# A change to a kernel

A Trainium2 kernel in raw Bass. Each change is traced through the code before it is run; then its result is given, and at the end why.

## The inputs

From the reference program:

~~~python
D_MODEL = 1024
BATCH = 1
SEQ = 256
DEPTH = 2
EPS = 1e-6
GLA_HEADS = 4
GLA_DK = 128
GLA_DV = 256
GLA_GATE_RANK = 16
GLA_GATE_TAU = 16.0
GLA_CHUNK = 64
GLA_PROJ = GLA_HEADS * (2 * GLA_DK + 2 * GLA_DV) + GLA_GATE_RANK
SWA_HEADS = 16
SWA_KV_HEADS = 4
SWA_GROUP = SWA_HEADS // SWA_KV_HEADS
SWA_HEAD_DIM = 64
SWA_WINDOW = 128
SWA_BLOCK = 128
ROT_DIM = SWA_HEAD_DIM // 4
ROPE_THETA = 500000.0
PEER_HEADS = 8
PEER_N_KEYS = 128
PEER_EXPERTS = PEER_N_KEYS * PEER_N_KEYS
PEER_TOPK = 16
PEER_QDIM = 256
PEER_BLOCK = 128
CHUNK = 64
Q_BLOCK = 128
D_FF = 4 * D_MODEL
A_HEADS = 4
A_DQK = 128
A_DV = D_MODEL // A_HEADS
B_HEADS = 8
B_NOPE = 128
B_ROPE = 64
B_VDIM = D_MODEL // B_HEADS
B_QLORA = 384
B_KVLORA = 256
ROPE_THETA_2 = 10000.0
N_A = DEPTH // 2
N_B = DEPTH - N_A
A_PROJ = A_HEADS * (2 * A_DQK + A_DV) + D_MODEL + 2 * A_HEADS
_drawn_inputs = setup_inputs
def setup_inputs(seed=0):
    out = dict(first_inputs(seed))
    for name, value in second_inputs(seed + 1).items():
        if name != "x":
            out[name + "_2"] = value
    return out
def setup_inputs(seed=0):
    import zlib
    import numpy as np
    out = dict(_drawn_inputs(seed))
    spreads = {}
    factors = {'norm_g': 3.314,
     'gla_b_g2': 4.359,
     'gla_norm_g': 7.062,
     'kv_mod_b': 6.407,
     'kv_norm_g': 8.0,
     'swa_sinks': 8.0,
     'mod_b_2': 2.682,
     'norm_g_2': 3.094,
     'a_head_norm_2': 8.0,
     'b_q_norm_2': 8.0,
     'kv_mod_b_2': 8.0,
     'kv_norm_2': 8.0,
     'kv_lora_norm_2': 8.0}
    for name, (base, spread) in spreads.items():
        noise = np.random.default_rng([zlib.crc32(name.encode()), seed]).standard_normal(out[name].shape)
        drawn = base * np.exp(spread * noise) if base else spread * noise
        out[name] = __import__('jax').numpy.asarray(drawn.astype(out[name].dtype))
    for name, factor in factors.items():
        out[name] = (out[name] * factor).astype(out[name].dtype)
    return out
~~~

## The kernel

This version passes the check below. Parts that the changes do not touch are left out, as marked.

~~~python
from contextlib import ExitStack
import numpy as np
import concourse.bass as bass
from concourse import mybir
from concourse.alu_op_type import AluOpType as ALU
ACT = mybir.ActivationFunctionType
AX = mybir.AxisListType.X
F32 = mybir.dt.float32
I32 = mybir.dt.int32
U32 = mybir.dt.uint32
F32R = mybir.dt.float32r
P = 128
D = 1024
DC = D // P
SEQ = 256
NT = SEQ // P
EPS = 1e-6
SLAB = 2048
RING = 2
BANK = 512
NEG = -1.0e30
H_GLA, DV = 4, 256
GATE_TAU = 16.0
CHUNK = 64
SWA_H, SWA_KV, SWA_D = 16, 4, 64
PEER_H, KEYS, TOPK = 8, 128, 16
N_EXP = KEYS * KEYS
HK = PEER_H * TOPK
LORA_Q, LORA_KV, NOPE, ROPE, MLA_H = 384, 256, 128, 64, 8
# ... lines 30 to 38 left out
START = {}
# ... lines 40 to 42 left out
    START[_name] = N_SLABS
# ... lines 44 to 49 left out
TILES = 128
TILE0 = {}
# ... lines 52 to 54 left out
        TILE0[_name] = _at
        _at += 2 * _n
STRIPS = 28
FIRST_STRIPS = 6
LOOP_STRIPS = 11
MOD1 = [0, 6]
KVMOD1 = 12
MOD2 = [14, 20]
KVMOD2 = 26
SH1, SC1, G1, SH2, SC2, G2 = range(6)
COLS = {}
N_COLS = 0
for _name, _n in [("c", 8), ("c2", 8), ("mod_b", STRIPS * 8), ("norm1", 32), ("kvn1", 8), ("fin", 8),
                  ("norm2", 64), ("kvn2", 8), ("b_g2", 4), ("qn", 3), ("kvl", 2), ("pos", 4)]:
    COLS[_name] = N_COLS
# ... lines 70 to 82 left out
def build(nc, io, marks):
    new_marks = {}
    with ExitStack() as ctx:
        def sb(name, shape, dt=F32):
            return ctx.enter_context(nc.sbuf_tensor(name, shape, dt))
        def sem(name):
            return ctx.enter_context(nc.semaphore(name))
# ... lines 90 to 93 left out
        gate = sb("gate", [P, KEYS * SEQ])
        ring = sb("ring", [P, RING, SLAB])
        small = sb("small", [P, 4224])
        cols = sb("cols", [P, N_COLS])
# ... lines 98 to 100 left out
        modc = sb("modc", [P, STRIPS, 8])
# ... lines 102 to 107 left out
        iota = sb("iota", [P, P])
        band = sb("band", [P, 2 * P])
        after = sb("after", [P, 2 * P])
# ... lines 111 to 114 left out
        ps = ctx.enter_context(nc.psum_tensor("ps", [P, 8, BANK], F32))
        pos_i = sb("pos_i", [P, 4], I32)
        q_i = sb("q_i", [P, NT * 40], I32)
        split_hi = sb("split_hi", [P, 2, D], F32R)
        split_lo = sb("split_lo", [P, 2, D], F32R)
# ... lines 120 to 123 left out
            hT_lo = scope.enter_context(nc.sbuf_tensor("hT_lo", [P, DC, SEQ], F32R))
            hT_hi = scope.enter_context(nc.sbuf_tensor("hT_hi", [P, DC, SEQ], F32R))
        mod_w = sb("mod_w", [P, 2, D])
        mod_acc = sb("mod_acc", [P, D])[:, :]
        gate_hi = sb("gate_hi", [P, 2, SEQ], F32R)
        gate_lo = sb("gate_lo", [P, 2, SEQ], F32R)
# ... lines 130 to 143 left out
        def bc(ap, *shape):
            return ap.to_broadcast([P, *shape])
        common = Area(gate)
# ... lines 147 to 150 left out
        LAYER = common.at
        vector_steps, scalar_steps, tensor_steps, gpsimd_steps = (
            sem("vector_steps"), sem("scalar_steps"), sem("tensor_steps"), sem("gpsimd_steps"))
# ... lines 154 to 160 stand in the diff
        sems = {"V": vector_steps, "A": scalar_steps, "T": tensor_steps, "G": gpsimd_steps, "S": slab_used, "L": lo_free}
        inputs_landed = sem("inputs_landed")
        gla_in_landed = sem("gla_inputs_landed")
        head_norm_landed = sem("head_norm_landed")
        first_mod_landed = [[sem(f"first_mod_landed_{q}{k}") for k in range(DC)] for q in ("scalar", "gpsimd")]
        first_mod_used = sem("first_mod_used")
        mod_landed = [sem("mod_landed0"), sem("mod_landed1")]
        mod_used = sem("mod_used")
        strip_added = sem("strip_added")
        strip_summed = sem("strip_summed")
        strip_stored = sem("strip_stored")
        u_drained = sem("u_drained")
        hot_rows, hot_cols = sem("hot_rows"), sem("hot_cols")
        hot_equal = sem("hot_equal")
        mlp_drained, mlp_squared, hid_made = sem("mlp_drained"), sem("mlp_squared"), sem("hid_made")
        routes_full = sem("routes_full")
        out_written = sem("out_written")
# ... lines 178 to 180 left out
            def step(self, mark=None):
                self.n += 1
                if mark:
                    new_marks[mark] = (self.key, self.n)
                return 1
            def wait_ge(self, semaphore, value):
                if self.seen.get(id(semaphore), 0) < value:
                    self.seen[id(semaphore)] = value
                    self.eng.wait_ge(semaphore, value)
        def when(mark):
            key, value = marks.get(mark, ("V", 1))
            return sems[key], value
# ... lines 193 to 196 left out
        def ps_reg(bank, col, n):
            return ps[:, bank, col:col + n]
# ... lines 199 to 220 left out
        mod_slots = [mod_w[:, k, :] for k in range(2)]
# ... lines 222 to 243 left out
        def first_mod_store(v, strips, bank):
            v.wait_ge(*when(f"first_strip{strips[1]}.sum"))
# ... lines 246 to 249 left out
        def strip_sum_tensor(acc, bank, at=0):
            for j in range(8):
                last = nc.tensor.matmul(ps[:, bank, at + j:at + j + 1], acc[:, j * P:(j + 1) * P], ones[:, 0:1],
                                        start=True, stop=True)
            return last
        def first_mod_tensor(t, strips, bank):
            for mark in free[bank]:
                t.wait_ge(*when(mark))
            for n, s in enumerate(strips):
                t.eng.wait_ge(first_mod_used, (s + 1) * DC)
# ... lines 260 to 287 stand in the diff
                v.wait_ge(vector_steps, v.n)
                nc.vector.tensor_tensor(diag, ident[:, :].unsqueeze(1).to_broadcast([P, 8, P]),
                                        source.unsqueeze(2).to_broadcast([P, 8, P]), ALU.mult) \
# ... lines 291 to 311 left out
        def stats_scalar(a, name, after, src=None, n=D, parts=NT):
# ... lines 313 to 359 left out
        def turned_vector(v, name, dst, mul=None, add=None, bank=0, chunks=DC, out=None):
# ... lines 361 to 372 left out
        def slab(t, s):
            for e in range(2):
                t.eng.wait_ge(slab_landed[s % RING][e], 16 * (s // RING + 1))
            return ring[:, s % RING, :]
        def gemm_T(t, name, weights, blocks, chunks, src, ready, bank=0, nbanks=4):
            per = min(blocks, 4 if chunks == 3 else SLAB // (chunks * P))
            for b in range(blocks):
# ... lines 380 to 385 left out
                for c in range(chunks):
                    for mark in ready(c):
                        t.wait_ge(*when(mark))
                    at = (b % per) * chunks * P + c * P
# ... lines 390 to 397 left out
        def gemm_M(t, name, weights, chunks, per, width, src, ready, bank=0):
# ... lines 399 to 403 left out
            for c in range(chunks):
# ... lines 405 to 408 left out
                for nb in range(nbs):
                    n = min(BANK, width - nb * BANK)
                    at = (c % per) * width + nb * BANK
# ... lines 412 to 422 left out
        def residual_vector(v, name, ready, bank=0, scale=None, returned=0):
            for i in range(NT):
                for nb in range(2):
                    b = bank + 2 * nb + i
                    cut = slice(nb * BANK, (nb + 1) * BANK)
# ... lines 428 to 599 left out
        def gla_scalar(a):
            for g in range(4):
                a.wait_ge(*when(f"gla_qk.full{g}"))
                dst = (q if g < 2 else k)[:, 2 * (g % 2):2 * (g % 2) + 2, :].rearrange("p a b -> p (a b)")
# ... lines 604 to 643 left out
        def gla_vector(v):
# ... lines 645 to 697 left out
            for n in range(NCH - 1):
                bk = 4 + 2 * (n % 2)
                v.wait_ge(*when(f"gla.kv{n}"))
                for h in range(H_GLA):
# ... lines 702 to 704 left out
                    else:
                        at = (n + 1) * CHUNK - 1
# ... lines 707 to 717 left out
            for i in range(NT):
                v.wait_ge(*when(f"gla.oc{i}0"))
                v.wait_ge(*when(f"gla.oc{i}1"))
                for h in range(H_GLA):
                    cut = slice(h * DV, (h + 1) * DV)
# ... lines 723 to 734 left out
        A = Area(small)
        e_sel = A.take(3, NT, HK)
        top_v = A.take(2 * PEER_H, TOPK)
        top_if = A.take(2 * PEER_H, TOPK)
# ... lines 739 to 743 left out
        c_pf = A.take(HK)
        match = A.take(4, TOPK, TOPK)
        s_left = cand2[:, 0:KEYS]
        assert A.at <= 4224
        B = Area(small)
        selT = B.take(3, SEQ)
        hot_c = [B.take(8, KEYS) for _ in range(2)]
        hot_r = [B.take(8, KEYS // 2) for _ in range(2)]
        assert B.at <= 4224
        def split_gemm_T(t, name, weights, blocks, hi, lo, nbanks=4):
# ... lines 754 to 776 left out
        def peer_score_tensor(t, l):
            split_gemm_T(t, f"pq{l}", f"peer_q{l}", 2 * PEER_H, hT_hi, hT_lo)
            for i in range(NT):
                for g in range(2 * PEER_H):
# ... lines 781 to 785 left out
                    ins = nc.tensor.matmul(ps[:, bk, (g % 4) * KEYS:(g % 4 + 1) * KEYS], peer_qT[:, g, i * P:(i + 1) * P],
# ... lines 787 to 789 left out
                        free[bk] = [f"sc{l}.out{i}{g // 4}"]
            for b in range(4):
                for mark in free[b]:
# ... lines 793 to 838 stand in the diff
                    for e in range(2):
# ... lines 840 to 859 stand in the diff
            a.wait_ge(x_kept, 16 * (l + 1))
            for c in range(DC):
                a.wait_ge(*when(f"n2_{l}.T{c}"))
                nc.scalar.activation(hT_hi[:, c, :], hT[:, c, :], ACT.Copy) \
                    .then_inc(scalar_steps, a.step(f"pq{l}.hi{c}"))
            for g in range(8):
                for e in range(2):
                    if g < 7:
                        split_hi_scalar(a, f"peer_q{l}", 0, g + 1, e)
                a.wait_ge(*when(f"pq{l}.full{g}"))
                nc.scalar.activation(peer_qT[:, 2 * g:2 * g + 2, :].rearrange("p a b -> p (a b)"),
                                     ps[:, g % 4, :], ACT.Copy).then_inc(scalar_steps, a.step(f"pq{l}.out{g}"))
            for i in range(NT):
                for g in range(4):
                    a.wait_ge(*when(f"sc{l}.full{i}{g}"))
                    nc.scalar.activation(scores[:, i, 4 * g:4 * g + 4, :].rearrange("p a b -> p (a b)"),
                                         ps[:, 4 + g, :], ACT.Copy).then_inc(scalar_steps, a.step(f"sc{l}.out{i}{g}"))
# ... lines 877 to 904 stand in the diff
            v.wait_ge(vector_steps, v.n)
            nc.vector.max_index(idx[:, 0:8], vals[:, 0:8], src).then_inc(vector_steps, v.step())
            nc.vector.match_replace(left, vals[:, 0:8], src, -3.0e38).then_inc(vector_steps, v.step())
# ... lines 908 to 911 left out
        def peer_choose_vector(v, l):
# ... lines 913 to 916 left out
            for i in range(NT):
# ... lines 918 to 922 left out
                nc.vector.tensor_copy(top_if, top_i).then_inc(vector_steps, v.step())
                for h in range(PEER_H):
# ... lines 925 to 931 left out
                    top16(v, cand, cand2, e_sel[:, 2, i, h * TOPK:(h + 1) * TOPK], c_i[:, h * TOPK:(h + 1) * TOPK])
                v.wait_ge(vector_steps, v.n)
                for part, (op, n) in enumerate(((ALU.logical_shift_right, 4), (ALU.bitwise_and, 15))):
                    nc.vector.tensor_scalar(c_part, c_i, n, None, op).then_inc(vector_steps, v.step())
                    v.wait_ge(vector_steps, v.n)
                    nc.vector.tensor_copy(c_pf, c_part).then_inc(vector_steps, v.step())
# ... lines 938 to 957 stand in the diff
                        v.wait_ge(vector_steps, v.n)
            w = e_sel[:, 2, :, :].rearrange("p t (h k) -> p (t h) k", k=TOPK)
            big = stat[:, 0:NT * PEER_H]
            nc.vector.tensor_copy(big.unsqueeze(2), w[:, :, 0:1]).then_inc(vector_steps, v.step())
            v.wait_ge(vector_steps, v.n)
            nc.vector.tensor_tensor(w, w, big.unsqueeze(2).to_broadcast([P, NT * PEER_H, TOPK]), ALU.subtract) \
                .then_inc(vector_steps, v.step(f"chosen{l}"))
            v.wait_ge(*when(f"weights{l}.exp"))
            nc.vector.tensor_reduce(big, w, AX, ALU.add).then_inc(vector_steps, v.step())
# ... lines 967 to 969 left out
            nc.vector.tensor_tensor(w, w, stat[:, 16:32].unsqueeze(2).to_broadcast([P, NT * PEER_H, TOPK]), ALU.mult) \
                .then_inc(vector_steps, v.step(f"weights{l}"))
            for i in range(NT):
# ... lines 973 to 975 left out
                nc.vector.tensor_copy(selT[:, :, i * P:(i + 1) * P],
                                      ps[:, 4 + i, 0:3 * P].rearrange("p (a b) -> p a b", a=3)) \
                    .then_inc(vector_steps, v.step(f"selT{l}"))
            v.wait_ge(vector_steps, v.n)
        def peer_turn_tensor(t, l):
            t.wait_ge(*when(f"weights{l}"))
            for i in range(NT):
                for mark in free[4 + i]:
                    t.wait_ge(*when(mark))
                for part in range(3):
                    ins = nc.tensor.transpose(ps[:, 4 + i, part * P:(part + 1) * P], e_sel[:, part, i, :], ident[:, :])
                ins.then_inc(tensor_steps, t.step(f"sel{l}.turned{i}"))
        GROUPS = SEQ // 8
        HALF = KEYS // 2
        def at(ap2d, i, step, off, n):
# ... lines 991 to 1055 stand in the diff
            t.eng.wait_ge(hot_cols, n_group + 1)
            t.eng.wait_ge(banks_free, n_group + 1)
            for n in range(8):
                ins = nc.tensor.matmul(ps[:, 5 + r % 2, n * HALF:(n + 1) * HALF], hot_c[r % 2][:, n, :],
                                       hot_r[r % 2][:, n, :], start=True, stop=True)
            ins.then_inc(routes_full, 1)
        def peer_out_tensor(t, l):
            t.eng.wait_ge(u_drained, (l + 1) * 68)
            for b in range(4):
                for n in range(4):
# ... lines 1066 to 1085 stand in the diff
                                                       start=False, stop=True, skip_group_check=True)
# ... lines 1087 to 1101 stand in the diff
            turn_name = f"peer{l}"
            for c in range(DC):
                b = 4 + 2 * (c // 4)
# ... lines 1105 to 1109 left out
                        ins.then_inc(tensor_steps, t.step(f"{turn_name}.back{2 * (c // 4) + i}"))
                        free[b + i] = [f"peer{l}.res.out{2 * (c // 4) + i}"]
            free[0] = free[1] = [f"peer{l}.y3"]
# ... lines 1113 to 1135 stand in the diff
                nc.scalar.activation(yT[:, 2 * b:2 * b + 2, :].rearrange("p a b -> p (a b)"), ps[:, b, :], ACT.Copy) \
                    .then_inc(scalar_steps, a.step(f"peer{l}.y{b}"))
        def peer_out_vector(v, l):
            v.eng.wait_ge(strip_stored, (l + 1) * LOOP_STRIPS)
            v.wait_ge(*when(f"peer{l}.full"))
            row_from_col(v, f"g2_{l}", modc[:, MOD1[l] + G2, :], 0, "V")
# ... lines 1142 to 1145 left out
        def double_norm_vector(v, name, gain, sc, sh, gain2, sc2, sh2, dst2):
# ... lines 1147 to 1149 left out
            nc.vector.scalar_tensor_tensor(out=scale_c[:, :], in0=modc[:, sc, :], scalar=1.0, in1=gain,
                                           op0=ALU.add, op1=ALU.mult).then_inc(vector_steps, v.step())
            nc.vector.scalar_tensor_tensor(out=scale_c2[:, :], in0=modc[:, sc2, :], scalar=1.0, in1=gain2,
                                           op0=ALU.add, op1=ALU.mult).then_inc(vector_steps, v.step())
# ... lines 1154 to 1240 left out
        def softmax_vector(v, at_, dst, scale, mask, sinks=None):
# ... lines 1242 to 1483 left out
        def mlstm_vector(v):
# ... lines 1485 to 1557 left out
            for i in range(NT):
                for h in range(H_GLA):
                    cut = slice(h * DV, (h + 1) * DV)
# ... lines 1561 to 1570 left out
        def mlp_tensor(t, l):
# ... lines 1572 to 1603 left out
            def step(i, first):
                for j in range(4):
                    t.eng.wait_ge(hid_made, i * 4 + (l * 16 + j + 1))
                    for e in range(2):
                        tile = TILE0[f"ffn2_{l}"] + 2 * j + e
                        c0 = 2 * j + e
                        t.eng.wait_ge(hi_made, i * 8 + (tile + 1))
                        for w, h in ((split_hi, hid_hi), (split_hi, hid_lo), (split_lo, hid_hi)):
                            if w is split_lo:
                                t.eng.wait_ge(lo_made, i * 8 + (tile + 1))
                            for nb in range(2):
                                for n in range(NT):
                                    src = h[:, 8 * i + c0, n * P:(n + 1) * P]
                                    ins = nc.tensor.matmul(ps[:, 4 + 2 * nb + n, :], src,
                                                           w[:, e, nb * BANK:(nb + 1) * BANK],
                                                           start=(first and c0 == 0 and h is hid_hi and w is split_hi),
                                                           stop=True, skip_group_check=True)
                                    if w is split_lo and nb == 0 and n == 0:
                                        ins.then_inc(hi_free, 1)
                        ins.then_inc(lo_free, 1)
# ... lines 1624 to 1628 left out
        def mlp_scalar(a, l, after_):
# ... lines 1630 to 1636 left out
            def drain(i, j):
                a.eng.wait_ge(lo_free, i * 8 + (TILE0[f"ffn1_{l}"] + 2 * j + 4))
                a.eng.wait_ge(hid_made, i * 4 + (l * 16 + j - 3))
                nc.scalar.activation(hid[:, j, :], ps[:, j, :], ACT.Relu).then_inc(mlp_drained, 1)
            def step(i):
                for j in range(4):
                    for e in range(2):
                        split_hi_scalar(a, f"ffn1_{l}", i, j, e)
                    if j:
                        drain(i, j - 1)
                    else:
                        drain(i - 1, 3)
# ... lines 1649 to 1815 left out
        def _(sp):
# ... lines 1817 to 1829 left out
            for k, (a, end, tiles) in enumerate(spans):
                for s in (a, a + 1):
                    for e in range(2):
                        if k:
                            before, _, tiles_before = spans[k - 1]
# ... lines 1835 to 1837 left out
                with sp.Fori(1, (end - a) // RING) as i:
                    for j in range(RING):
                        for e in range(2):
                            sp.wait_ge(*used_up(a, tiles, i * RING + (j - RING), e))
                            sp.dma_start(ring[:, (a + j) % RING, halves[e]],
                                         io["stream"][bass.ds(i * RING + (a + j), 1), :, halves[e]]
                                         .rearrange("a p n -> (a p) n")).then_inc(slab_landed[(a + j) % RING][e], 16)
                for s in range(a + (end - a) // RING * RING, end):
                    for e in range(2):
                        sp.wait_ge(*used_up(a, tiles, s - RING - a, e))
                        sp.dma_start(ring[:, s % RING, halves[e]], io["stream"][s, :, halves[e]]) \
                            .then_inc(slab_landed[s % RING][e], 16)
            key, n = marks.get("x.final", ("V", 1))
            sp.wait_ge(sems[key], n)
            sp.dma_start(io["out"], x[:, :, :]).then_inc(out_written, 16)
            sp.wait_ge(out_written, 16)
        @block.gpsimd
        def _(pool):
            g = Steps(pool, "G")
            constants_gpsimd(g)
            first_mod_loads(pool, range(2, FIRST_STRIPS))
            for free_at_first in (hi_free, lo_free, banks_free):
                pool.sem_inc(free_at_first, 2)
            for l in range(2):
                for i in range(NT):
# ... lines 1863 to 1871 stand in the diff
                pool.dma_start(x[:, :, :], io["x_kept"]).then_inc(x_back, 16)
            for name in ("ffn1_0", "ffn2_0", "ffn1_1", "ffn2_1"):
                split_lo_gpsimd(g, name, 0, 4)
        @block.scalar
        def _(act):
            a = Steps(act, "A")
            act.wait_ge(inputs_landed, ALL_INPUTS)
            nc.scalar.activation(c_act[:, :], cols[:, 0:16], ACT.Silu).then_inc(scalar_steps, a.step("c_act"))
# ... lines 1880 to 1916 left out
def pack(inputs):
    f = np.float32
    def T(w):
        k, n = w.shape
        b = w.reshape(k // P, P, n // P, P).transpose(2, 1, 0, 3).reshape(n // P, P, -1)
        per = 4 if k == LORA_Q else SLAB // b.shape[2]
# ... lines 1923 to 1962 left out
    def strips(w):
        return w.reshape(DC, P, -1, D).transpose(2, 0, 1, 3).reshape(-1, P, D)
    mod = np.concatenate([strips(g["mod_w"][0]), strips(g["mod_w"][1]), strips(g["kv_mod_w"]),
# ... lines 1966 to 1985 left out
def kernel(**inputs):
# ... lines 1987 to 1990 left out
    for _ in range(2):
        nc = bacc.Bacc("TRN2", target_bir_lowering=False, num_devices=1)
        io = {name: nc.dram_tensor(f"in_{name}", a.shape, mybir.dt.from_np(a.dtype), kind="ExternalInput").ap()
              for name, a in arrays.items()}
        io["out"] = nc.dram_tensor("out_x", (P, NT, D), F32, kind="ExternalOutput").ap()
        io["x_kept"] = nc.dram_tensor("x_kept", (P, NT, D), F32, kind="Internal").ap()
# ... lines 1997 to 2000 left out
~~~

## The check

Each version is built for the chip and then run in the instruction-level simulator with its race detector on. The run must end, and the outputs must be finite and agree with the reference within bounds. A version can fail by a data race, a semaphore race, a deadlock, NaN or inf, wrong values, a read of memory that it has not written, or a refusal by the build. The simulator fills memory that was never written with NaN and refuses most reads of bytes that still belong to an earlier tile.

## Change 1, to the kernel above

~~~diff
--- before.py
+++ after.py
@@ -154,7 +154,7 @@
         slab_landed = [[sem(f"slab_landed{j}_{e}") for e in range(2)] for j in range(RING)]
         slab_used = sem("slab_used")
         hi_made, lo_made = sem("hi_made"), sem("lo_made")
-        gate_lo_made = [sem("gate_lo_made_gpsimd"), sem("gate_lo_made_vector")]
+        gate_lo_made = sem("gate_lo_made")
         hi_free, lo_free = sem("hi_free"), sem("lo_free")
         banks_free = sem("routes_banks_free")
         x_kept, x_back = sem("x_kept"), sem("x_back")
@@ -260,28 +260,35 @@
                 strip_sum_tensor(first_acc[:, s % 2, :], bank, 8 * n) \
                     .then_inc(tensor_steps, t.step(f"first_strip{s}.sum"))
             free[bank] = [f"first_strip{strips[1]}"]
-        def strip_chunk_load(a, i, s0, k, head):
-            done = s0 - FIRST_STRIPS
-            if not (head and done == 0 and k < 2):
-                a.eng.wait_ge(mod_used, i * DC + (done * DC + k - 1))
-            a.eng.dma_start(mod_slots[k % 2], io["mod"][bass.ds(i * DC + (s0 * DC + k), 1), :, :]
-                            .rearrange("a p n -> (a p) n")).then_inc(mod_landed[k % 2], 16)
-        def strip_chunk_vector(v, i, s0, k, c0):
-            done = s0 - FIRST_STRIPS
-            v.eng.wait_ge(mod_landed[k % 2], i * 64 + (64 * done + 16 * (k // 2) + 16))
+        def strip_loads_gpsimd(pool, l):
+            def load(i, k):
+                pool.dma_start(mod_slots[k % 2], io["mod"][bass.ds(i * DC + ((FIRST_STRIPS + l * LOOP_STRIPS) * DC + k), 1), :, :]
+                               .rearrange("a p n -> (a p) n")).then_inc(mod_landed[k % 2], 16)
+            pool.wait_ge(u_drained, (l + 1) * 68)
+            for k in range(DC):
+                if l or k >= 2:
+                    pool.wait_ge(mod_used, l * LOOP_STRIPS * DC + k - 1)
+                load(0, k)
+            with pool.Fori(1, LOOP_STRIPS) as i:
+                for k in range(DC):
+                    pool.wait_ge(mod_used, i * DC + (l * LOOP_STRIPS * DC + k - 1))
+                    load(i, k)
+        def strip_chunk_vector(v, l, q, k, c0):
+            before = l * LOOP_STRIPS * DC
+            v.eng.wait_ge(mod_landed[k % 2], q * 8 + (8 * before + 16 * (k // 2) + 16))
             if k == 0:
                 ins = nc.vector.tensor_scalar(mod_acc, mod_slots[0], c_act[:, c0:c0 + 1], None, ALU.mult)
             else:
-                v.eng.wait_ge(mod_used, i * DC + (done * DC + k))
+                v.eng.wait_ge(mod_used, q + (before + k))
                 ins = nc.vector.scalar_tensor_tensor(out=mod_acc, in0=mod_slots[k % 2],
                                                      scalar=c_act[:, c0 + k:c0 + k + 1], in1=mod_acc,
                                                      op0=ALU.mult, op1=ALU.add)
             ins.then_inc(mod_used, 1)
-        def strip_store_vector(v, i, s0):
-            v.eng.wait_ge(strip_summed, i + (s0 - FIRST_STRIPS + 1))
+        def strip_store_vector(v, s):
+            v.eng.wait_ge(strip_summed, s - (FIRST_STRIPS - 1))
             nc.vector.tensor_tensor(
-                modc[:, bass.ds(i + s0, 1), :].rearrange("p a n -> p (a n)"), ps_reg(4, 0, 8),
-                cols[:, bass.ds(i * 8 + (COLS["mod_b"] + 8 * s0), 8)], ALU.add).then_inc(strip_stored, 1)
+                modc[:, bass.ds(s, 1), :].rearrange("p a n -> p (a n)"), ps_reg(7, 0, 8),
+                cols[:, bass.ds(s * 8 + COLS["mod_b"], 8)], ALU.add).then_inc(strip_stored, 1)
         def row_from_col(v_or_t, name, source, bank, who):
             if who == "V":
                 v = v_or_t
@@ -793,46 +800,52 @@
                     t.wait_ge(*when(mark))
             first_tile = TILE0[f"u{l}"]
             def u_slab(i, j):
-                t.eng.wait_ge(u_drained, i * 4 + (l * 68 + j + 1))
+                t.eng.wait_ge(u_drained, i * 8 + (l * 68 + j + 1))
                 for e in range(2):
                     tile = first_tile + 2 * j + e
-                    out = ps[:, j, e * SEQ:(e + 1) * SEQ]
-                    t.eng.wait_ge(hi_made, i * 8 + (tile + 1))
+                    out = ps[:, j % 4, e * SEQ:(e + 1) * SEQ]
+                    t.eng.wait_ge(hi_made, i * 16 + (tile + 1))
                     for part in (hT_hi, hT_lo):
                         for c in range(DC):
                             nc.tensor.matmul(out, split_hi[:, e, c * P:(c + 1) * P], part[:, c, :],
                                              start=(part is hT_hi and c == 0), stop=False)
-                    t.eng.wait_ge(lo_made, i * 8 + (tile + 1))
+                    t.eng.wait_ge(lo_made, i * 16 + (tile + 1))
                     for c in range(DC):
                         ins = nc.tensor.matmul(out, split_lo[:, e, c * P:(c + 1) * P], hT_hi[:, c, :],
                                                start=False, stop=(c == DC - 1))
                         if c == 0:
                             ins.then_inc(hi_free, 1)
                     ins.then_inc(lo_free, 1)
-            with t.eng.Fori(0, 11) as i:
-                for j in range(4):
+            with t.eng.Fori(0, 3) as i:
+                for j in range(8):
                     u_slab(i, j)
-            for j in range(3):
-                u_slab(11, j)
+            for j in range(6):
+                u_slab(3, j)
             peer_turn_tensor(t, l)
-            u_slab(11, 3)
-            with t.eng.Fori(12, 16) as i:
-                for j in range(4):
-                    for r in range(2):
-                        routes_group_tensor(t, i * 8 + (2 * l * GROUPS + 2 * j + r - 96), r)
+            for j in range(6, 8):
+                u_slab(3, j)
+            def routed(i):
+                for j in range(8):
+                    routes_group_tensor(t, i * 8 + (2 * l * GROUPS + j - GROUPS), j % 2)
                     u_slab(i, j)
+            with t.eng.Fori(4, 8) as i:
+                routed(i)
             t.seen.clear()
-        def split_hi_scalar(a, name, i, j, e):
+        def strip_sum(t, chunks_used):
+            t.eng.wait_ge(mod_used, chunks_used)
+            strip_sum_tensor(mod_acc, 7).then_inc(strip_summed, 1)
+        def split_hi_scalar(a, name, i, j, e, per=4):
             tile = TILE0[name] + 2 * j + e
             s = START[name] + j
             slot = s % RING
             if name in ("v0", "v1"):
-                a.eng.wait_ge(lo_free, i * 8 + (tile + 1))
-                nc.scalar.activation(gate_hi[:, e, :], gate[:, bass.ds(i * (8 * SEQ) + (2 * j + e) * SEQ, SEQ)], ACT.Copy)
-            a.eng.wait_ge(slab_landed[slot][e], i * 32 + 16 * (s // RING + 1))
-            a.eng.wait_ge(hi_free, i * 8 + (tile + 1))
+                a.eng.wait_ge(lo_free, i * (2 * per) + (tile + 1))
+                nc.scalar.activation(gate_hi[:, e, :], at(gate, i, 2 * per * SEQ, (2 * j + e) * SEQ, SEQ), ACT.Copy)
+            a.eng.wait_ge(slab_landed[slot][e], i * (8 * per) + 16 * (s // RING + 1))
+            a.eng.wait_ge(hi_free, i * (2 * per) + (tile + 1))
             nc.scalar.activation(split_hi[:, e, :], ring[:, slot, e * D:(e + 1) * D], ACT.Copy).then_inc(hi_made, 1)
         def split_lo_gpsimd(g, name, i0, i1):
+            g.eng.wait_ge(lo_made, i0 * 8 + TILE0[name])
             with g.eng.Fori(i0, i1) as i:
                 for j in range(4):
                     slot = (START[name] + j) % RING
@@ -840,20 +853,18 @@
                         tile = TILE0[name] + 2 * j + e
                         g.eng.wait_ge(hi_made, i * 8 + (tile + 1))
                         g.eng.wait_ge(lo_free, i * 8 + (tile + 1))
-                        if name in ("v0", "v1") and i0 == 0:
-                            cut = gate[:, bass.ds(i * (8 * SEQ) + (2 * j + e) * SEQ, SEQ)]
-                            nc.gpsimd.tensor_tensor(gate_lo[:, e, :], cut, gate_hi[:, e, :].bitcast(F32),
-                                                    ALU.subtract).then_inc(gate_lo_made[0], 1)
                         nc.gpsimd.tensor_tensor(split_lo[:, e, :], ring[:, slot, e * D:(e + 1) * D],
                                                 split_hi[:, e, :].bitcast(F32), ALU.subtract).then_inc(lo_made, 1)
             g.seen.clear()
-        def gate_lo_vector(v, l, i, j, e):
-            tile = TILE0[f"v{l}"] + 2 * j + e
-            v.eng.wait_ge(hi_made, i * 8 + (tile + 1))
-            v.eng.wait_ge(lo_free, i * 8 + (tile + 1))
-            cut = gate[:, bass.ds(i * (8 * SEQ) + (2 * j + e) * SEQ, SEQ)]
-            nc.vector.tensor_tensor(gate_lo[:, e, :], cut, gate_hi[:, e, :].bitcast(F32), ALU.subtract) \
-                .then_inc(gate_lo_made[1], 1)
+        def split_lo_vector(v, name, i, j, e):
+            tile = TILE0[name] + 2 * j + e
+            v.eng.wait_ge(hi_made, i * 16 + (tile + 1))
+            v.eng.wait_ge(lo_free, i * 16 + (tile + 1))
+            if name in ("v0", "v1"):
+                nc.vector.tensor_tensor(gate_lo[:, e, :], at(gate, i, 16 * SEQ, (2 * j + e) * SEQ, SEQ),
+                                        gate_hi[:, e, :].bitcast(F32), ALU.subtract).then_inc(gate_lo_made, 1)
+            nc.vector.tensor_tensor(split_lo[:, e, :], ring[:, (START[name] + j) % RING, e * D:(e + 1) * D],
+                                    split_hi[:, e, :].bitcast(F32), ALU.subtract).then_inc(lo_made, 1)
         def peer_score_scalar(a, l):
             for e in range(2):
                 split_hi_scalar(a, f"peer_q{l}", 0, 0, e)
@@ -877,28 +888,29 @@
             for j in range(4):
                 nc.scalar.activation(stat[:, 60 + j:61 + j], zeros[:, 0:1], ACT.Copy).then_inc(u_drained, 1)
             def drain(i, j):
-                a.eng.wait_ge(lo_free, i * 8 + (TILE0[f"u{l}"] + 2 * j + 4))
-                nc.scalar.activation(gate[:, bass.ds(i * (8 * SEQ) + 2 * j * SEQ, 2 * SEQ)] if not isinstance(i, int)
-                                     else gate[:, i * 8 * SEQ + 2 * j * SEQ:i * 8 * SEQ + 2 * (j + 1) * SEQ],
-                                     ps[:, j, :], ACT.Gelu).then_inc(u_drained, 1)
+                a.eng.wait_ge(lo_free, i * 16 + (TILE0[f"u{l}"] + 2 * j + 4))
+                nc.scalar.activation(at(gate, i, 16 * SEQ, 2 * j * SEQ, 2 * SEQ), ps[:, j % 4, :], ACT.Gelu) \
+                    .then_inc(u_drained, 1)
             def step(i, first=False):
-                for j in range(4):
+                for j in range(8):
                     for e in range(2):
-                        split_hi_scalar(a, f"u{l}", i, j, e)
+                        split_hi_scalar(a, f"u{l}", i, j, e, 8)
                     if j:
                         drain(i, j - 1)
                     elif not first:
-                        drain(i - 1, 3)
+                        drain(i - 1, 7)
+                    if j == 4 and isinstance(i, int) and i == 3:
+                        a.wait_ge(*when(f"chosen{l}"))
+                        w = e_sel[:, 2, :, :].rearrange("p a b -> p (a b)")
+                        nc.scalar.activation(w, w, ACT.Exp).then_inc(scalar_steps, a.step(f"weights{l}.exp"))
             step(0, True)
-            with a.eng.Fori(1, 11) as i:
+            with a.eng.Fori(1, 3) as i:
                 step(i)
             a.seen.clear()
-            a.wait_ge(*when(f"chosen{l}"))
-            w = e_sel[:, 2, :, :].rearrange("p a b -> p (a b)")
-            nc.scalar.activation(w, w, ACT.Exp).then_inc(scalar_steps, a.step(f"weights{l}.exp"))
-            with a.eng.Fori(11, 16) as i:
+            step(3)
+            with a.eng.Fori(4, 8) as i:
                 step(i)
-            drain(15, 3)
+            drain(7, 7)
             a.seen.clear()
         def top16(v, src, left, vals, idx):
             nc.vector.max(vals[:, 0:8], src).then_inc(vector_steps, v.step())
@@ -938,20 +950,16 @@
                     v.wait_ge(vector_steps, v.n)
                     for hh in range(2):
                         cut = slice(hh * 64, hh * 64 + 64)
-                        for h in range(4):
-                            hg = 4 * hh + h
-                            nc.vector.tensor_tensor(
-                                match[:, h, :, :],
-                                c_pf[:, hg * TOPK:(hg + 1) * TOPK].unsqueeze(2).to_broadcast([P, TOPK, TOPK]),
-                                iota[:, 0:TOPK].unsqueeze(1).to_broadcast([P, TOPK, TOPK]), ALU.is_equal) \
-                                .then_inc(vector_steps, v.step())
+                        ranks = match.rearrange("p a b c -> p (a b) c")
+                        nc.vector.tensor_tensor(
+                            ranks, c_pf[:, cut].unsqueeze(2).to_broadcast([P, 4 * TOPK, TOPK]),
+                            iota[:, 0:TOPK].unsqueeze(1).to_broadcast([P, 4 * TOPK, TOPK]), ALU.is_equal) \
+                            .then_inc(vector_steps, v.step())
                         v.wait_ge(vector_steps, v.n)
-                        for h in range(4):
-                            hg = 4 * hh + h
-                            nc.vector.tensor_tensor(
-                                match[:, h, :, :], match[:, h, :, :],
-                                top_if[:, 2 * hg + part, :].unsqueeze(1).to_broadcast([P, TOPK, TOPK]), ALU.mult) \
-                                .then_inc(vector_steps, v.step())
+                        ids = top_if.rearrange("p (h q) k -> p h q k", q=2)[:, 4 * hh:4 * hh + 4, part, :]
+                        nc.vector.tensor_tensor(
+                            match, match, ids.unsqueeze(2).to_broadcast([P, 4, TOPK, TOPK]), ALU.mult) \
+                            .then_inc(vector_steps, v.step())
                         v.wait_ge(vector_steps, v.n)
                         nc.vector.tensor_reduce(e_sel[:, part, i, cut], match.rearrange("p a b c -> p (a b) c"),
                                                 AX, ALU.add).then_inc(vector_steps, v.step())
@@ -991,65 +999,73 @@
             if isinstance(i, int):
                 return ap2d[:, i * step + off:i * step + off + n]
             return ap2d[:, bass.ds(i * step + off, n)]
-        def routes_group_vector(v, p, i, r, first):
-            if not (first and r < 2 and p == 0):
-                v.eng.wait_ge(routes_full, i * 4 + (p * GROUPS + r - 1))
+        def routes_group_vector(v, p, i, j, first):
+            r = j % 2
+            if not (first and j < 2 and p == 0):
+                v.eng.wait_ge(routes_full, i * 8 + (p * GROUPS + j - 1))
             keys = iota[:, (p % 2) * HALF:(p % 2 + 1) * HALF].unsqueeze(1).to_broadcast([P, 8, HALF])
-            part = [at(selT[:, n, :], i, 32, 8 * r, 8) for n in range(3)]
-            nc.vector.tensor_tensor(hot_r[r % 2], keys, part[0].unsqueeze(2).to_broadcast([P, 8, HALF]),
+            part = [at(selT[:, n, :], i, 64, 8 * j, 8) for n in range(3)]
+            nc.vector.tensor_tensor(hot_r[r], keys, part[0].unsqueeze(2).to_broadcast([P, 8, HALF]),
                                     ALU.is_equal).then_inc(hot_equal, 1)
-            nc.vector.tensor_tensor(hot_c[r % 2], iota[:, :].unsqueeze(1).to_broadcast([P, 8, KEYS]),
+            nc.vector.tensor_tensor(hot_c[r], iota[:, :].unsqueeze(1).to_broadcast([P, 8, KEYS]),
                                     part[1].unsqueeze(2).to_broadcast([P, 8, KEYS]), ALU.is_equal).then_inc(hot_cols, 1)
-            v.eng.wait_ge(hot_equal, i * 4 + (p * GROUPS + r + 1))
-            nc.vector.tensor_tensor(hot_r[r % 2], hot_r[r % 2], part[2].unsqueeze(2).to_broadcast([P, 8, HALF]),
+            v.eng.wait_ge(hot_equal, i * 8 + (p * GROUPS + j + 1))
+            nc.vector.tensor_tensor(hot_r[r], hot_r[r], part[2].unsqueeze(2).to_broadcast([P, 8, HALF]),
                                     ALU.mult).then_inc(hot_rows, 1)
-            if r:
-                routes_merge_vector(v, p, i, r - 1)
-            elif not first:
-                routes_merge_vector(v, p, i - 1, 3)
-        def routes_merge_vector(v, p, i, r):
-            v.eng.wait_ge(routes_full, i * 4 + (p * GROUPS + r + 1))
+        def routes_merge_vector(v, p, i, j):
+            v.eng.wait_ge(routes_full, i * 8 + (p * GROUPS + j + 1))
             gv = gate[:, :].rearrange("p (n t) -> p n t", t=SEQ)[:, (p % 2) * HALF:(p % 2 + 1) * HALF, :]
             if isinstance(i, int):
-                dst = gv[:, :, 32 * i + 8 * r:32 * i + 8 * r + 8]
+                dst = gv[:, :, 64 * i + 8 * j:64 * i + 8 * j + 8]
             else:
-                dst = gv[:, :, bass.ds(i * 32 + 8 * r, 8)]
-            nc.vector.tensor_tensor(dst, dst, ps[:, 5 + r % 2, :].rearrange("p (t n) -> p n t", t=8),
+                dst = gv[:, :, bass.ds(i * 64 + 8 * j, 8)]
+            nc.vector.tensor_tensor(dst, dst, ps[:, 5 + j % 2, :].rearrange("p (t n) -> p n t", t=8),
                                     ALU.mult).then_inc(banks_free, 1)
+        def routed_slab_vector(v, name, l, i, j, first):
+            odd = name[0] == "v"
+            p = 2 * l + odd
+            routes_group_vector(v, p, i, j, first)
+            if first and j == 0 and not odd:
+                v.eng.wait_ge(lo_made, TILE0[name] + TILES // 2)
+            for e in range(2):
+                split_lo_vector(v, name, i, j + (0 if odd else 32), e)
+            if first and j == 1:
+                v.eng.wait_ge(u_drained, (l + 1) * 68 if odd else l * 68 + 4 + 32)
+            if j:
+                routes_merge_vector(v, p, i, j - 1)
+            elif not first:
+                routes_merge_vector(v, p, i - 1, 7)
+            if odd:
+                if j == 0 and not first:
+                    strip_store_vector(v, i + (l * LOOP_STRIPS + FIRST_STRIPS - 1))
+                strip_chunk_vector(v, l, i * DC, j, 8 * l)
         def peer_routes_vector(v, l):
-            s0 = FIRST_STRIPS + l * LOOP_STRIPS
-            p = 2 * l
-            v.eng.wait_ge(u_drained, l * 68 + 4 + 32)
-            for r in range(4):
-                routes_group_vector(v, p, 0, r, True)
-            with v.eng.Fori(1, 8) as i:
-                for r in range(4):
-                    routes_group_vector(v, p, i, r, False)
-            routes_merge_vector(v, p, 7, 3)
-            p = 2 * l + 1
-            v.eng.wait_ge(u_drained, (l + 1) * 68)
-            def both(i, first):
-                for r in range(4):
-                    routes_group_vector(v, p, i, r, first)
-                    if r == 0 and not first:
-                        strip_store_vector(v, i - 1, s0)
-                    for k in (2 * r, 2 * r + 1):
-                        strip_chunk_vector(v, i, s0, k, 0 if s0 < MOD2[0] else 8)
-            both(0, True)
-            with v.eng.Fori(1, 8) as i:
-                both(i, False)
-            routes_merge_vector(v, p, 7, 3)
-            assert s0 + 8 == MOD2[0] or s0 > MOD2[0]
-            with v.eng.Fori(8, LOOP_STRIPS) as i:
-                for k in range(DC):
-                    gate_lo_vector(v, l, i, k // 2, k % 2)
-                    if k == 0:
-                        strip_store_vector(v, i - 1, s0)
-                    strip_chunk_vector(v, i, s0, k, 8)
-            strip_store_vector(v, LOOP_STRIPS - 1, s0)
-            with v.eng.Fori(LOOP_STRIPS, 16) as i:
-                for k in range(DC):
-                    gate_lo_vector(v, l, i, k // 2, k % 2)
+            s0 = l * LOOP_STRIPS + FIRST_STRIPS
+            for name in (f"u{l}", f"v{l}"):
+                for j in range(8):
+                    routed_slab_vector(v, name, l, 0, j, True)
+                with v.eng.Fori(1, 4) as i:
+                    for j in range(8):
+                        routed_slab_vector(v, name, l, i, j, False)
+                routes_merge_vector(v, 2 * l + (name[0] == "v"), 3, 7)
+            def slab(i, j):
+                for e in range(2):
+                    split_lo_vector(v, f"v{l}", i, j, e)
+            assert FIRST_STRIPS + 8 == MOD2[0]
+            for i0, i1, c0 in ((4, 6, 8 * l), (6, 7, 8)):
+                with v.eng.Fori(i0, i1) as i:
+                    for j in range(8):
+                        slab(i, j)
+                        if j % 4 == 0:
+                            strip_store_vector(v, i * 2 + (s0 - 5 + j // 4))
+                        for k in (2 * j, 2 * j + 1):
+                            strip_chunk_vector(v, l, i * 16 + (k // DC * DC - 32), k % DC, c0)
+            for j in range(8):
+                slab(7, j)
+                if j == 0:
+                    strip_store_vector(v, s0 + 9)
+                strip_chunk_vector(v, l, 80, j, 8)
+            strip_store_vector(v, s0 + 10)
             v.seen.clear()
         def routes_group_tensor(t, n_group, r):
             t.eng.wait_ge(hot_rows, n_group + 1)
@@ -1066,20 +1082,21 @@
                     nc.tensor.matmul(ps[:, b, n * P:(n + 1) * P], zeros[:, :], zeros[:, :], start=(n == 0), stop=True,
                                      skip_group_check=True)
             first_tile = TILE0[f"v{l}"]
-            done = l * LOOP_STRIPS
-            def body(i, strip, routes):
-                for j in range(4):
+            before = LOOP_STRIPS * DC * l
+            def body(i, routes, sums):
+                for j in range(8):
                     if routes:
-                        routes_group_tensor(t, i * 4 + ((2 * l + 1) * GROUPS + j), j)
+                        routes_group_tensor(t, i * 8 + ((2 * l + 1) * GROUPS + j), j % 2)
+                    if j in sums:
+                        strip_sum(t, sums[j])
                     for e in range(2):
                         tile = first_tile + 2 * j + e
-                        t.eng.wait_ge(hi_made, i * 8 + (tile + 1))
+                        t.eng.wait_ge(hi_made, i * 16 + (tile + 1))
                         for w, g in ((split_hi, gate_hi), (split_hi, gate_lo), (split_lo, gate_hi)):
                             if g is gate_lo:
-                                half = 0 if routes else 1
-                                t.eng.wait_ge(gate_lo_made[half], i * 8 + (64 * (l - half) + 2 * j + e + 1))
+                                t.eng.wait_ge(gate_lo_made, i * 16 + (TILES * l + 2 * j + e + 1))
                             if w is split_lo:
-                                t.eng.wait_ge(lo_made, i * 8 + (tile + 1))
+                                t.eng.wait_ge(lo_made, i * 16 + (tile + 1))
                             for d in range(DC):
                                 ins = nc.tensor.matmul(ps[:, d // 2, (d % 2) * SEQ:(d % 2 + 1) * SEQ],
                                                        w[:, e, d * P:(d + 1) * P], g[:, e, :],
@@ -1087,15 +1104,13 @@
                                 if d == 0 and w is split_lo:
                                     ins.then_inc(hi_free, 1)
                         ins.then_inc(lo_free, 1)
-                if strip:
-                    t.eng.wait_ge(mod_used, i * DC + (done * DC + DC))
-                    strip_sum_tensor(mod_acc, 4).then_inc(strip_summed, 1)
-            with t.eng.Fori(0, 8) as i:
-                body(i, True, True)
-            with t.eng.Fori(8, LOOP_STRIPS) as i:
-                body(i, True, False)
-            with t.eng.Fori(LOOP_STRIPS, 16) as i:
-                body(i, False, False)
+            body(0, True, {})
+            with t.eng.Fori(1, 4) as i:
+                body(i, True, {0: i * DC + before})
+            with t.eng.Fori(4, 7) as i:
+                body(i, False, {0: i * 16 + (before - 32), 4: i * 16 + (before - 24)})
+            body(7, False, {0: before + 80})
+            strip_sum(t, before + 88)
             t.seen.clear()
             new_marks[f"peer{l}.full"] = ("L", 2 + first_tile + TILES)
             t.eng.wait_ge(strip_stored, (l + 1) * LOOP_STRIPS)
@@ -1113,23 +1128,12 @@
             free[2] = free[3] = [f"peer{l}.y3"]
             row_from_col(t, f"g2_{l}", None, 0, "T")
         def peer_out_scalar(a, l):
-            v0 = FIRST_STRIPS + l * LOOP_STRIPS
-            a.eng.wait_ge(banks_free, (2 * l + 1) * GROUPS + 2)
-            for i0, i1 in ((0, 8), (8, LOOP_STRIPS), (LOOP_STRIPS, 16)):
-                if i0 == 8:
-                    a.eng.wait_ge(banks_free, (2 * l + 2) * GROUPS + 2)
-                if i0 == 0:
-                    for j in range(4):
+            for half in range(2):
+                a.eng.wait_ge(banks_free, (2 * l + 1 + half) * GROUPS + 2)
+                with a.eng.Fori(4 * half, 4 * half + 4) as i:
+                    for j in range(8):
                         for e in range(2):
-                            strip_chunk_load(a, 0, v0, 2 * j + e, True)
-                            split_hi_scalar(a, f"v{l}", 0, j, e)
-                    i0 = 1
-                with a.eng.Fori(i0, i1) as i:
-                    for j in range(4):
-                        for e in range(2):
-                            if i1 <= LOOP_STRIPS:
-                                strip_chunk_load(a, i, v0, 2 * j + e, False)
-                            split_hi_scalar(a, f"v{l}", i, j, e)
+                            split_hi_scalar(a, f"v{l}", i, j, e, 8)
             a.seen.clear()
             a.wait_ge(*when(f"peer{l}.full"))
             for b in range(4):
@@ -1863,9 +1867,8 @@
                     g.wait_ge(*when(f"n2_{l}.xn{i}"))
                 pool.dma_start(io["x_kept"], x[:, :, :]).then_inc(x_kept, 16)
                 split_lo_gpsimd(g, f"peer_q{l}", 0, 2)
-                split_lo_gpsimd(g, f"u{l}", 0, 16)
-                split_lo_gpsimd(g, f"v{l}", 0, 8)
-                split_lo_gpsimd(g, f"v{l}", 8, 16)
+                split_lo_gpsimd(g, f"u{l}", 0, 8)
+                strip_loads_gpsimd(pool, l)
                 g.wait_ge(*when(f"peer{l}.full"))
                 pool.wait_ge(strip_stored, (l + 1) * LOOP_STRIPS)
                 pool.wait_ge(x_kept, 16 * (l + 1))
~~~

### Trace

1. Hunks in order.
- `gate_lo_made` becomes one semaphore.
- Strip loads move from the scalar queue to the gpsimd queue (`mod_w`, `mod_landed`, `mod_used`, waiting on `u_drained`). Chunk and store helpers are reindexed, and the store reads bank 7, not 4.
- u loops on tensor run 8 slabs per trip, with banks `j % 4`. `strip_sum` is new, and `split_hi_scalar` gains `per`.
- `split_lo_gpsimd` gains a `lo_made` wait and loses its gate part. `split_lo_vector` writes `gate_lo` and `split_lo`.
- Scalar u steps are 8 wide, with the Exp at slab 28.
- `peer_choose_vector` merges four ops into one, twice.
- Vector routes, merges, splits and strips are interleaved anew.
- `peer_out_tensor` trips, `strip_sum` on bank 7, `peer_out_scalar` loops, and the gpsimd program with u cut to `0, 8`.

2. Can two producers of `lo_made` mix? Gpsimd does u with i 0..7, 4 slabs each: slabs 0..31, tiles 0..63. Vector's first u split comes after `v.eng.wait_ge(lo_made, TILE0[name] + TILES // 2)`, that is TILE0+64, so all gpsimd increments are in. It then makes tiles 64..127 (`j + 32`, i*16, i 0..3), then v tiles 0..127 (i 0..3, 4..6, 7). Gpsimd's next producer is `peer_q1`, or `ffn1_0` after layer 1, and it begins with `g.eng.wait_ge(lo_made, i0 * 8 + TILE0[name])`, the total through v. The producers are serial, and every threshold names one set of increments.

3. Counts for `split_hi_scalar` with `per=8`: 16 tiles per trip; `slab_landed` moves i*64, since 8 slabs are 4 uses of a slot at 16 each. For ffn and peer_q, `per=4` gives 8 and 32, the old values. Ring slot parity is unaffected, since 32 and 8 are even. `used_up` is left out; the printed caller gates reloads per tile half, and both made-counters keep one increment per tile.

4. u on tensor: Fori(0,3) gives slabs 0..23; i=3 gives 24..29, the turn, 30, 31; `routed` for i 4..7 gives 32..63. Slab s waits `u_drained` at 68l+s+1, with 4 primed, so slab s-4 is drained, and that is the last user of bank s%4. Routes at i=4, j=0: group 32+64l-32 = 64l, the first of the layer. Drain of slab s waits TILE0+2s+4 on `lo_free`, with 2 primed: tiles through 2s+1 done.

5. Does the Exp move deadlock? Scalar, after splitting slab 28 and draining 27, waits `chosen{l}`. Vector reaches it through choose, which needs only the scores. Tensor finishes 28 and 29 (lo from gpsimd), then waits `weights{l}`, which vector makes after the Exp. Scalar splits 29 right after the Exp. No cycle.

6. Vector, first u trip: j=0 makes hot group 0, waits lo_made TILE0+64 and splits slab 32. Tile 64 needs tile 62 done, tile 65 needs 63. j=1 makes group 1 and splits slab 33: tile 66 needs tile 64 done, which tensor does with group 0 (`banks_free` primed 2) and the lo of step 0. Then it waits `u_drained` at 68l+36, slabs 0..31. Scalar drains slab 31 after splitting slab 32, which needs only tiles 62 and 63 on tensor. Met. Group 0 is then merged into keys 0..63, all drained, while scalar writes keys 64 and up.

7. Middle trip, slab j: the hot pair is rewritten after `routes_full` reaches group j-2. Tensor group j needs `banks_free` n+1, that is merge j-2, done in vector step j-1. Split of slab j needs tensor's slab j-1, whose hot group and lo were made one step earlier. Last: `routes_merge_vector(..., 3, 7)` takes group 31. This closes both for u and for v.

8. v start: scalar waits `banks_free` (2l+1)*32+2, all first-half merges. Vector's own read of `gate` in `split_lo_vector` follows `hi_made`, so the merges are complete through scalar; the read does not lean on DVE issue order, which the Trainium skill says is unsafe for a same-engine read after write. The second half waits (2l+2)*32+2, from vector's merge after i=3, before tiles 64 and up. Merges into keys 64..127 start after `u_drained` (l+1)*68 at j=1. During i 0..3 the splits read only keys 0..63.

9. Is anything overwritten early? `gate_hi` and `gate_lo` are rewritten after `lo_free` says tile T-2 is done. `split_hi` of T+2 waits `hi_free`, given by T's first lo matmul, which waited `lo_made`, hence vector's read is over. Tensor's `gate_lo_made` wait is i*16+128l+2j+e+1, one vector increment per v tile, 128 per layer. Consistent.

10. Strip loads: chunk n waits `mod_used` n-1, so chunk n-2, the last user of the slot, is consumed. That chunk waited its landing, so one DMA per slot semaphore is in flight. Vector waits q*8+704l+16*(k//2)+16; strip 1, k=0: 64+16. Right. Totals are 88 chunks per layer. The first two loads with l=0 have no slot wait, but `u_drained` 68 puts them behind scalar's whole u phase. Gpsimd finishes its u share first, which needs nothing from strips.

11. Strip indices, l=0, s0=6. i=1 stores 1+5=6. i=4, j=0 stores 8+1=9, strip 3, then chunks q=32; j=4 stores 10, chunks q=40. i=6 stores 13 and 14, chunks q=64 and 72 with c0=8, matching MOD2[0]=14. i=7 stores 15, chunks q=80; the end stores 16. Sums on tensor: 3 for i 1..3 (8,16,24), 6 for i 4..6 (32 to 72), 80, and 88: eleven. Layer 1 has c0 8 throughout and strips 17..27.

12. Cycle through strips? Tensor at i=4, j=4 waits mod_used 40. Vector makes chunks 2j, 2j+1 after slab j, so strip 4 ends in step 3, and its slab 3 split needs only tensor slab 2. Vector's store at j=4 waits the sum after splitting slab 4, which needs tensor slab 3, ahead of the sum in tensor order. At i=1, j=0 the sum follows routes group 8, whose hot data vector makes first in that step. The final sum wants 88, reached after vector slab 7, j=7. No cycle.

13. `mod_acc`: chunk 0 of the next strip follows a store that waited `strip_summed`. Bank 7: scores were read by scalar long before, and tensor has since waited on scalar's later `hi_made`. The next sum waits `mod_used` values issued after the store of the previous strip on vector; the Trainium skill describes VectorE's queue as strict FIFO with a pipeline drain between ops, and the old bank 4 sum had this same edge. Routes use 5 and 6, accumulation 0..3, the turn 4 and 5. Later transposes into 4..7 keep `wait_ge(strip_stored, ...)`. So bank 7 has no third user.

14. Choose: `c_pf[:, cut]` is [P,64] broadcast to [P,64,16]. `ids` takes rows 2h+part for four heads, [P,4,16], broadcast to [P,4,16,16]: three free dims, a legal tensor_tensor, all SBUF, same start partition. Values equal the four old ops. Waits between the equality, product and reduce remain.

15. Build: `at` is a closure name bound before any engine body runs, and its integer and expression branches serve i=0, 3, 7. Vector's split has two SBUF inputs at partition 0 and an F32R output, as `gate_lo` had. The gpsimd DMA has no transpose, so it is legal on SWDGE. No new buffers.

16. Weighing: no fault found. The riskiest new access is vector's write of `split_lo` for tile 64 after gpsimd's, closed by the `lo_made` wait at TILE0+64 with the `lo_free` wait. Next is bank 7 reuse, closed by `mod_used` and `strip_summed`. Residual doubt lies in the left-out `used_up` and the race detector's view of bank 7. The forecast is a pass.

Verdict before the run: it passes the check (chance of passing: 86 in 100).

### Result

The version passed the check. It also gave the right result on a Trainium2 chip.

## Why change 1 passed

A near version failed with a data race:

~~~text
RaceCondition: Single-core race (core 0)
WRITE(mod_w) without proper synchronization with prior op READ(hT_lo) which is PE instruction #2237, but this WRITE is only synchronized with PE instructions through #2228. The current op is SDMA packets on SWDGE queue 0 (qPoolDynamic) engines 0,1,2,3,4,5,6,7,8,9,10,11,12,13,14,15 (#33 on engine 0).
Prior Instruction I-11618 :  PE Matmult out=[dt.float32@ps_set+1536:[[4096, 128], [1, 256]]] in=[dt.float32r@hT_lo_set:[[2048, 128], [1, 256]], dt.float32r@split_hi_set:[[2048, 128], [1, 128]]] start_tensor_calc=False stop_tensor_calc=False tile_size=(128, 128) tile_position=(0, 0) 
[cut]
~~~

From that version to this one (the hunks that bear on the fault; 4 others are left out):

~~~diff
--- before.py
+++ after.py
@@ -265,4 +265,5 @@
                 pool.dma_start(mod_slots[k % 2], io["mod"][bass.ds(i * DC + ((FIRST_STRIPS + l * LOOP_STRIPS) * DC + k), 1), :, :]
                                .rearrange("a p n -> (a p) n")).then_inc(mod_landed[k % 2], 16)
+            pool.wait_ge(u_drained, (l + 1) * 68)
             for k in range(DC):
                 if l or k >= 2:
@@ -824,13 +825,10 @@
             for j in range(6, 8):
                 u_slab(3, j)
-            def routed(i, first):
+            def routed(i):
                 for j in range(8):
                     routes_group_tensor(t, i * 8 + (2 * l * GROUPS + j - GROUPS), j % 2)
-                    if j == 0 and not first:
-                        strip_sum(t, i * DC + (88 * l - 32))
                     u_slab(i, j)
-            routed(4, True)
-            with t.eng.Fori(5, 8) as i:
-                routed(i, False)
+            with t.eng.Fori(4, 8) as i:
+                routed(i)
             t.seen.clear()
         def strip_sum(t, chunks_used):
@@ -1038,34 +1036,35 @@
             elif not first:
                 routes_merge_vector(v, p, i - 1, 7)
-            if j == 0 and strip:
-                strip_store_vector(v, i + (strip - 1))
-            strip_chunk_vector(v, l, i + (4 if odd else 0), j, 0 if l == 0 else 8)
+            if odd:
+                if j == 0 and not first:
+                    strip_store_vector(v, i + (l * LOOP_STRIPS + FIRST_STRIPS - 1))
+                strip_chunk_vector(v, l, i * DC, j, 8 * l)
         def peer_routes_vector(v, l):
+            s0 = l * LOOP_STRIPS + FIRST_STRIPS
+            for name in (f"u{l}", f"v{l}"):
+                for j in range(8):
+                    routed_slab_vector(v, name, l, 0, j, True)
+                with v.eng.Fori(1, 4) as i:
+                    for j in range(8):
+                        routed_slab_vector(v, name, l, i, j, False)
+                routes_merge_vector(v, 2 * l + (name[0] == "v"), 3, 7)
+            def slab(i, j):
+                for e in range(2):
+                    split_lo_vector(v, f"v{l}", i, j, e)
             assert FIRST_STRIPS + 8 == MOD2[0]
-            s0 = l * LOOP_STRIPS + FIRST_STRIPS
+            for i0, i1, c0 in ((4, 6, 8 * l), (6, 7, 8)):
+                with v.eng.Fori(i0, i1) as i:
+                    for j in range(8):
+                        slab(i, j)
+                        if j % 4 == 0:
+                            strip_store_vector(v, i * 2 + (s0 - 5 + j // 4))
+                        for k in (2 * j, 2 * j + 1):
+                            strip_chunk_vector(v, l, i * 16 + (k // DC * DC - 32), k % DC, c0)
             for j in range(8):
-                routed_slab_vector(v, f"u{l}", l, 0, j, True, 0)
-            with v.eng.Fori(1, 4) as i:
-                for j in range(8):
-                    routed_slab_vector(v, f"u{l}", l, i, j, False, s0)
-            routes_merge_vector(v, 2 * l, 3, 7)
-            for j in range(8):
-                routed_slab_vector(v, f"v{l}", l, 0, j, True, s0 + 4)
-            with v.eng.Fori(1, 4) as i:
-                for j in range(8):
-                    routed_slab_vector(v, f"v{l}", l, i, j, False, s0 + 4)
-            routes_merge_vector(v, 2 * l + 1, 3, 7)
-            with v.eng.Fori(4, 7) as i:
-                for j in range(8):
-                    for e in range(2):
-                        split_lo_vector(v, f"v{l}", i, j, e)
-                    if j == 0:
-                        strip_store_vector(v, i + (s0 + 3))
-                    strip_chunk_vector(v, l, i + 4, j, 8)
-            for j in range(8):
-                for e in range(2):
-                    split_lo_vector(v, f"v{l}", 7, j, e)
+                slab(7, j)
                 if j == 0:
-                    strip_store_vector(v, s0 + LOOP_STRIPS - 1)
+                    strip_store_vector(v, s0 + 9)
+                strip_chunk_vector(v, l, 80, j, 8)
+            strip_store_vector(v, s0 + 10)
             v.seen.clear()
         def routes_group_tensor(t, n_group, r):
~~~

The weak place is storage that `mod_w` shares with the u phase's operand. `hT_lo` is allocated through `scope`, then `mod_w = sb(...)` follows; the scope's opening is not printed, but the message reports a WRITE of `mod_w` against a READ of `hT_lo`. The change moves the strip loads to gpsimd, which splits only u slabs 0..31.

The deciding line is `pool.wait_ge(u_drained, (l + 1) * 68)`. Per layer that is 4 primes plus 64 drains. `drain(7, 7)` waits `lo_free` at TILE0+130, which is 2 primed plus 128 tiles, so every u matmul has finished before a load.

The near version lacked it. Gpsimd's last split waits `lo_free` at TILE0+64, which proves tiles 0..61 only. The message's matmul writes `ps_set+1536`, bank 3, column 0, likely tile 62 (slab 31, e=0).

The wait alone would likely hang the near version (not run): its vector program consumed chunks during u, so tensor would stall before 68. The hunks that drop the u-phase sum and put chunks under `if odd:` make the wait possible.

The rule, that a reused address needs its last reader ordered before the new write, comes from the message. In the kernel before the change the loads stood in `peer_out_scalar`, behind scalar's own last drain.

The trace in hindsight. The forecast was right, but the main risk was not named. Step 10 quotes the right wait ("`u_drained` 68 puts them behind scalar's whole u phase") yet treats only slot reuse and never sees that `mod_w` lies over `hT_lo`. Step 16 then ranks `split_lo` and bank 7 as riskiest; the near run points to `mod_w`.

Step 13, "So bank 7 has no third user", is false: besides the sum and store, scores use `ps[:, 4 + g, :]` with g=3, and the back transposes reach bank 7. The waits it names do order them.

The counts in steps 3, 4, 6, 11 and 12 recount correctly. Step 2's "the total through v" and step 3 on `used_up` rest on left-out lines. The pass settles the simulator side of the doubts over `used_up` and bank 7.

To carry over. When loads move to another engine's queue, check whether the destination was allocated after a closed scope, and count whether that queue's own waits cover the last reader of the old tensor there. Check too that no consumer of the loads must run before that wait can be met.
